# Gated GELU rebuilt on three shared in-place SBUF buffers, with paired output stores and reworked load, store and semaphore bookkeeping

A Trainium2 kernel in Tile, reviewed for correctness before it was run.

## The reference

~~~python
import numpy as np
from scipy.special import erf
def setup_inputs():
    batch, seq, dim = (32, 512, 2048)
    return {'x': np.random.randn(batch, seq, dim).astype(np.float32)}
def reference(x: np.ndarray) -> np.ndarray:
    half_dim = x.shape[-1] // 2
    x1, x2 = (x[..., :half_dim].copy(), x[..., half_dim:].copy())
    gelu_x1 = 0.5 * x1 * (1 + erf(x1 / np.sqrt(2)))
    return (gelu_x1 * x2).astype(np.float32)
import numpy as _np_drawn
_drawn = setup_inputs
def setup_inputs():
    _np_drawn.random.seed(182683824)
    return _drawn()
~~~

## The kernel before

This version passed the check below.

~~~python
from contextlib import ExitStack
import concourse.bass as bass
import concourse.tile as tile
from concourse import bass_utils, mybir
from concourse._compat import with_exitstack
GELU = mybir.ActivationFunctionType.Gelu
@with_exitstack
def kernel_body(
    ctx: ExitStack,
    tc: tile.TileContext,
    x: bass.AP,
    out: bass.AP,
):
    nc = tc.nc
    P = nc.NUM_PARTITIONS
    x_flat = x.flatten_outer_dims()
    out_flat = out.flatten_outer_dims()
    n_rows, dim = x_flat.shape
    half = dim // 2
    R = 8
    x_t = x_flat.rearrange("(n p r) d -> n p r d", p=P, r=R)
    o_t = out_flat.rearrange("(n p r) d -> n p r d", p=P, r=R)
    n_tiles = x_t.shape[0]
    x_bufs = [nc.alloc_sbuf_tensor(f"x{k}_tile", [P, R, dim], x.dtype) for k in range(2)]
    o_bufs = [nc.alloc_sbuf_tensor(f"o{k}_tile", [P, R, half], out.dtype) for k in range(2)]
    first = [nc.alloc_semaphore(f"first{j}") for j in range(2)]
    ready = [nc.alloc_semaphore(f"ready{k}") for k in range(2)]
    gelu_done = nc.alloc_semaphore("gelu_done")
    mul_done = nc.alloc_semaphore("mul_done")
    tail_stored = nc.alloc_semaphore("tail_stored")
    opened = nc.alloc_semaphore("opened")
    scrap = nc.alloc_sbuf_tensor("scrap_tile", [8, 128], x.dtype)
    n = {sem.name: 0 for sem in [*first, *ready, gelu_done, mul_done, tail_stored, opened]}
    def counted(ins, sem, by):
        ins.then_inc(sem, by)
        n[sem.name] += by
    def load(i, rows, sem):
        ins = nc.sync.dma_start(out=x_bufs[i % 2][:, rows, :], in_=x_t[i][:, rows, :])
        counted(ins, sem, 16)
        return ins
    def store(queue, i, rows, sem):
        queue.wait_ge(mul_done, n[mul_done.name])
        counted(
            queue.dma_start(out=o_t[i][:, rows, :], in_=o_bufs[i % 2][:, rows, :]), sem, 16
        )
    opening = nc.scalar.dma_start(out=scrap[:, :], in_=x_t[0][:8, 0, :128])
    counted(opening, opened, 16)
    for ins in (
        opening,
        load(0, slice(0, 4), first[0]),
        load(0, slice(4, 8), first[1]),
        load(1, slice(0, 8), ready[1]),
    ):
        tc.no_tile_sem_insts.add(ins.ins.name)
    tc.close()
    tc.compile()
    for i in range(n_tiles):
        k = i % 2
        last = i == n_tiles - 1
        pieces = i == 0 or last
        steps = ((0, 2), (2, 4), (4, 8)) if pieces else ((0, 5), (5, 8))
        for lo, hi in steps:
            rows = slice(lo, hi)
            if i == 0 and lo % 4 == 0:
                nc.scalar.wait_ge(first[lo // 4], 16)
            elif lo == 0:
                nc.scalar.wait_ge(ready[k], n[ready[k].name])
            counted(
                nc.scalar.activation(
                    out=o_bufs[k][:, rows, :], in_=x_bufs[k][:, rows, :half], func=GELU
                ),
                gelu_done,
                1,
            )
            nc.vector.wait_ge(gelu_done, n[gelu_done.name])
            counted(
                nc.vector.tensor_mul(
                    out=o_bufs[k][:, rows, :],
                    in0=o_bufs[k][:, rows, :],
                    in1=x_bufs[k][:, rows, half:],
                ),
                mul_done,
                1,
            )
            if pieces and hi % 4 == 0:
                if last:
                    store(nc.sync, i, slice(hi - 4, hi), tail_stored)
                else:
                    store(nc.scalar, i, slice(hi - 4, hi), ready[k])
        if not pieces:
            if i == n_tiles - 2:
                store(nc.sync, i, slice(0, R), tail_stored)
            else:
                store(nc.scalar, i, slice(0, R), ready[k])
        if i + 2 < n_tiles:
            nc.sync.wait_ge(mul_done, n[mul_done.name])
            load(i + 2, slice(0, R), ready[k])
    nc.scalar.wait_ge(opened, 16)
    nc.scalar.drain()
    for sem in (*first, *ready, opened):
        nc.scalar.sem_clear(sem)
    nc.vector.drain()
    nc.vector.sem_clear(gelu_done)
    nc.sync.sem_clear(mul_done)
    nc.sync.wait_ge(tail_stored, n[tail_stored.name]).then_inc(
        tail_stored, -n[tail_stored.name]
    )
_INS = ['x']
_OUTS = [((32, 512, 1024), 'float32')]
def kernel(**inputs):
    import numpy as _np
    import concourse.bacc as _bacc
    import concourse.tile as _tile
    from concourse import mybir as _mybir
    from concourse.bass_utils import run_bass_kernel_spmd as _run
    nc = _bacc.Bacc("TRN2", target_bir_lowering=False, num_devices=1)
    arrays, args = {}, []
    for name in _INS:
        a = _np.ascontiguousarray(inputs[name])
        if a.dtype.kind in "iu":
            a = a.astype(_np.int64)
        arrays[f"in_{name}_dram"] = a
        args.append(nc.dram_tensor(f"in_{name}_dram", a.shape, _mybir.dt.from_np(a.dtype), kind="ExternalInput").ap())
    for i, (shape, dtype) in enumerate(_OUTS):
        dt = _mybir.dt.from_np(_np.dtype(dtype))
        args.append(nc.dram_tensor(f"out_{i}_dram", shape, dt, kind="ExternalOutput").ap())
    with _tile.TileContext(nc) as tc:
        kernel_body(tc, *args)
    r = _run(nc, [arrays], core_ids=[0])
    got = tuple(r.results[0][f"out_{i}_dram"] for i in range(len(_OUTS)))
    return got[0]
~~~

## The change

The separate input and output buffers give way to three 64 KiB-per-partition buffers. Each holds a whole input tile as interleaved half-rows, and products are packed back into rows that have already been consumed. An even tile writes its result to the low eight slots of its own buffer and the following odd tile fills the high eight. Tiles 2 to 13 can then leave as one contiguous store per pair. Three loaded buffers also let an extra tile be fetched ahead, with `mul_done` and the `ready` semaphores ordering reuse of the buffers.

~~~diff
--- before.py
+++ after.py
@@ -17,15 +17,27 @@
     out_flat = out.flatten_outer_dims()
     n_rows, dim = x_flat.shape
     half = dim // 2
     R = 8
-    x_t = x_flat.rearrange("(n p r) d -> n p r d", p=P, r=R)
-    o_t = out_flat.rearrange("(n p r) d -> n p r d", p=P, r=R)
-    n_tiles = x_t.shape[0]
-    x_bufs = [nc.alloc_sbuf_tensor(f"x{k}_tile", [P, R, dim], x.dtype) for k in range(2)]
-    o_bufs = [nc.alloc_sbuf_tensor(f"o{k}_tile", [P, R, half], out.dtype) for k in range(2)]
+    n_tiles = n_rows // (P * R)
+    PAIRED = range(2, n_tiles - 2)
+    def rows_of(flat, i):
+        if i in PAIRED:
+            first = (i - i % 2) * P * R
+            block = flat[first : first + 2 * P * R, :]
+            return block.rearrange("(p r) d -> p r d", p=P)[:, (i % 2) * R : (i % 2 + 1) * R, :]
+        return flat[i * P * R : (i + 1) * P * R, :].rearrange("(p r) d -> p r d", p=P)
+    bufs = [nc.alloc_sbuf_tensor(f"m{k}_tile", [P, 2 * R, half], x.dtype) for k in range(3)]
+    def buf_of(i):
+        return 1 if i % 2 else i % 4
+    def x_rows(i, lo, hi, part):
+        pairs = bufs[buf_of(i)][:, 2 * lo : 2 * hi, :].rearrange("p (r two) d -> p r two d", two=2)
+        return pairs[:, :, part, :]
+    def out_rows(i, lo, hi):
+        at = (i % 2) * R
+        return bufs[buf_of(i - i % 2)][:, at + lo : at + hi, :]
     first = [nc.alloc_semaphore(f"first{j}") for j in range(2)]
-    ready = [nc.alloc_semaphore(f"ready{k}") for k in range(2)]
+    ready = [nc.alloc_semaphore(f"ready{k}") for k in range(3)]
     gelu_done = nc.alloc_semaphore("gelu_done")
     mul_done = nc.alloc_semaphore("mul_done")
     tail_stored = nc.alloc_semaphore("tail_stored")
     opened = nc.alloc_semaphore("opened")
@@ -33,69 +45,80 @@
     n = {sem.name: 0 for sem in [*first, *ready, gelu_done, mul_done, tail_stored, opened]}
     def counted(ins, sem, by):
         ins.then_inc(sem, by)
         n[sem.name] += by
-    def load(i, rows, sem):
-        ins = nc.sync.dma_start(out=x_bufs[i % 2][:, rows, :], in_=x_t[i][:, rows, :])
+    def load(i, lo, hi, sem):
+        pairs = bufs[buf_of(i)][:, 2 * lo : 2 * hi, :].rearrange("p (r two) d -> p r (two d)", two=2)
+        ins = nc.sync.dma_start(out=pairs, in_=rows_of(x_flat, i)[:, lo:hi, :])
         counted(ins, sem, 16)
         return ins
-    def store(queue, i, rows, sem):
+    def store(queue, i, lo, hi, sem):
         queue.wait_ge(mul_done, n[mul_done.name])
         counted(
-            queue.dma_start(out=o_t[i][:, rows, :], in_=o_bufs[i % 2][:, rows, :]), sem, 16
+            queue.dma_start(out=rows_of(out_flat, i)[:, lo:hi, :], in_=out_rows(i, lo, hi)),
+            sem,
+            16,
         )
-    opening = nc.scalar.dma_start(out=scrap[:, :], in_=x_t[0][:8, 0, :128])
+    def store_pair(queue, i, sem):
+        queue.wait_ge(mul_done, n[mul_done.name])
+        base = (i - 1) * P * R
+        both = out_flat[base : base + 2 * P * R, :].rearrange("(p r) d -> p r d", p=P)
+        counted(queue.dma_start(out=both, in_=bufs[buf_of(i - 1)][:, :, :]), sem, 16)
+    opening = nc.scalar.dma_start(out=scrap[:, :], in_=x_flat[:8, :128])
     counted(opening, opened, 16)
     for ins in (
         opening,
-        load(0, slice(0, 4), first[0]),
-        load(0, slice(4, 8), first[1]),
-        load(1, slice(0, 8), ready[1]),
+        load(0, 0, 4, first[0]),
+        load(0, 4, 8, first[1]),
+        load(1, 0, 8, ready[1]),
+        load(2, 0, 8, ready[2]),
     ):
         tc.no_tile_sem_insts.add(ins.ins.name)
     tc.close()
     tc.compile()
     for i in range(n_tiles):
-        k = i % 2
+        k = buf_of(i)
         last = i == n_tiles - 1
         pieces = i == 0 or last
         steps = ((0, 2), (2, 4), (4, 8)) if pieces else ((0, 5), (5, 8))
         for lo, hi in steps:
-            rows = slice(lo, hi)
             if i == 0 and lo % 4 == 0:
                 nc.scalar.wait_ge(first[lo // 4], 16)
             elif lo == 0:
                 nc.scalar.wait_ge(ready[k], n[ready[k].name])
             counted(
-                nc.scalar.activation(
-                    out=o_bufs[k][:, rows, :], in_=x_bufs[k][:, rows, :half], func=GELU
-                ),
+                nc.scalar.activation(out=x_rows(i, lo, hi, 0), in_=x_rows(i, lo, hi, 0), func=GELU),
                 gelu_done,
                 1,
             )
             nc.vector.wait_ge(gelu_done, n[gelu_done.name])
             counted(
                 nc.vector.tensor_mul(
-                    out=o_bufs[k][:, rows, :],
-                    in0=o_bufs[k][:, rows, :],
-                    in1=x_bufs[k][:, rows, half:],
+                    out=out_rows(i, lo, hi),
+                    in0=x_rows(i, lo, hi, 0),
+                    in1=x_rows(i, lo, hi, 1),
                 ),
                 mul_done,
                 1,
             )
             if pieces and hi % 4 == 0:
                 if last:
-                    store(nc.sync, i, slice(hi - 4, hi), tail_stored)
+                    store(nc.sync, i, hi - 4, hi, tail_stored)
                 else:
-                    store(nc.scalar, i, slice(hi - 4, hi), ready[k])
-        if not pieces:
-            if i == n_tiles - 2:
-                store(nc.sync, i, slice(0, R), tail_stored)
-            else:
-                store(nc.scalar, i, slice(0, R), ready[k])
-        if i + 2 < n_tiles:
+                    store(nc.scalar, i, hi - 4, hi, ready[0])
+        if i == n_tiles - 2:
+            store(nc.sync, i, 0, R, tail_stored)
+        elif i == 1:
+            store(nc.scalar, i, 0, R, ready[0])
+        elif i % 2 and i in PAIRED:
+            store_pair(nc.scalar, i, ready[buf_of(i - 1)])
+        if i % 2 and i + 2 < n_tiles:
             nc.sync.wait_ge(mul_done, n[mul_done.name])
-            load(i + 2, slice(0, R), ready[k])
+            load(i + 2, 0, R, ready[1])
+            if i + 3 < n_tiles:
+                a = buf_of(i + 3)
+                nc.sync.wait_ge(ready[a], n[ready[a].name])
+                load(i + 3, 0, R, ready[a])
     nc.scalar.wait_ge(opened, 16)
     nc.scalar.drain()
     for sem in (*first, *ready, opened):
         nc.scalar.sem_clear(sem)
~~~

## The check

The check is the build for the chip, then a run in the instruction-level simulator with its race detector on. The run must end, and the outputs must be finite and agree with the reference within bounds. The ways it can end:

A. it passes
B. a data race: two accesses to the same memory (SBUF, PSUM or DRAM) that nothing orders, a PSUM bank conflict among them
C. a semaphore race: a wait that different increments can meet, or an increment or clear that is not ordered with a wait and can change what the wait sees
D. deadlock or hang: instructions wait on each other for ever, whether the build finds the cycle, the simulator stops, or the run times out
E. NaN or inf turns up in an output or on the way
F. wrong values: finite, but they differ from the reference by more than the check allows
G. a read of memory that was never written or still holds another tile's data, or an access out of bounds
H. the build refuses the kernel: no space, an operand or instruction that the hardware rules do not allow, or a check of the builder such as low-precision accumulation
I. the chip stops the program with an error

## The review, before the run

There are 16384 rows, so `n_tiles` is 16 and `PAIRED` is tiles 2 to 13. Odd tiles use buffer 1, tiles 0, 4, 8, 12 use buffer 0, and tiles 2, 6, 10, 14 use buffer 2.

**Space and layout.** Three buffers of 16×1024 fp32 take 192 KiB per partition, the same total as before. Row r lands in slots 2r and 2r+1, and `x_rows` reads exactly those. For pairs, `rows_of` gives each partition 16 consecutive rows, and `store_pair` writes slots 0..15 to the same rows. Tiles 0, 1, 14, 15 use the unpaired mapping on both sides. These are safe.

**Overlap inside one multiply.** For an even tile, `out_rows(i, 0, 5)` is slots 0..4 while the inputs are slots 0..9. Output slot r is written while slots 2r and 2r+1 are read, so an ascending stream never overwrites unread data. The Trainium skill's VectorE page gives `tensor_tensor` no two-port mode, so the halves are not streamed concurrently. Values hold.

**Multiply against earlier multiply.** Step (5,8) writes slots 5..7, which step (0,5) read. An odd tile writes slots 8..15, which the even tile's multiplies read. Only VectorE program order separates these, because the `gelu_done` wait does not include the previous multiply. They are write-after-read on one in-order engine, with no read-after-write. This should be accepted, with some residual risk.

**ACT against VectorE.** Each multiply waits on the cumulative `gelu_done`. The GELU of a later step touches slots disjoint from the running multiply: 10, 12, 14 against 0..9, and in tile 0, 4, 6 against 0..3. Safe.

**Loads into reused buffers.**
- Buffer 1 is reloaded after `nc.sync.wait_ge(mul_done, ...)` through the odd tile, and its product lives elsewhere. Safe.
- Buffers 0 and 2 also wait on `ready[a]`. For load 4 that is 48, the three stores of tiles 0 and 1. For load 6 it is 32, load 2 plus the pair store. Nothing else is in flight on those semaphores, so the waits demand full completion.
- No cycle: load i+2 is issued before SP blocks on the pair store, and ACT already holds the next even tile.

**Counts on `ready[0]`.**

| Event | Total |
|---|---|
| three stores, tiles 0 and 1 | 48 |
| load 4 | 64 |
| pair store 5 | 80 |
| load 8 | 96 |
| pair store 9 | 112 |
| load 12 | 128 |
| pair store 13 | 144 |

ACT waits for 128 at tile 12. After `store_pair(nc.scalar, i, ready[buf_of(i - 1)])` at i=13, the only later wait on this semaphore would be the one before load 16. That is skipped by `if i + 3 < n_tiles`. Tile 14 waits on `ready[2]` and tile 15 on `ready[1]`. Nobody waits for 144.

The tail then runs `nc.scalar.wait_ge(opened, 16)`, `nc.scalar.drain()` and `nc.scalar.sem_clear(sem)` over all of `ready`. ACT's drain waits for the engine, not for a DMA that it issued. The skill's DMA page says that only the full completion increment shows the data has landed. So the +16 of the last pair store has no order against the clear of `ready[0]`. It could land afterwards and leave the semaphore nonzero. Nor does anything hold the end of the program for output rows 12288 to 14335, since `tail_stored` covers tiles 14 and 15 only.

In the old code the store of tile 13 shared `ready[1]` with load 15, and ACT waited for the sum at tile 15. Three-buffer rotation removed that cover.

`ready[1]`, `ready[2]`, `first` and `opened` are all waited to their full counts before the clear. SP's waits on `ready` precede loads that ACT waits for. `mul_done` and `gelu_done` are cleared by engines that saw the last increments.

**Numerics.** The same GELU and fp32 product as before, and every element read has been loaded.

Least trusted place: the clear of `ready[0]` after the unwaited pair store of tiles 12 and 13. In simulated time that store probably finishes early, so only an ordering check would object.

A 0.15, B 0.13, C 0.64, D 0.02, E 0.01, F 0.02, G 0.01, H 0.02, I 0.00

Forecast: C

## The result

The version failed with a data race.

~~~text
RaceCondition: Single-core race (core 0)
WRITE(m0_tile) without proper synchronization with prior op READ(m0_tile) which is DVE instruction #1, but this WRITE is only synchronized with DVE instructions through #0.
Prior Instruction I-91 : DVE TensorTensor wait:S[gelu_done]>=1 out=[dt.float32@m0_tile_set:[[16384, 128], [1, 2048]]] in=[dt.float32@m0_tile_set:[[16384, 128], [2048, 2], [1, 1024]], dt.float32@m0_tile_set+1024:[[16384, 128], [2048, 2], [1, 1024]]] op=AluOpType.mult  update:S[mul_done]++1
Current Instruction I-94 : DVE TensorTensor wait:S[gelu_done]>=2 out=[dt.float32@m0_tile_set+2048:[[16384, 128], [1, 2048]]] in=[dt.float32@m0_tile_set+4096:[[16384, 128], [2048, 2], [1, 1024]], dt.float32@m0_tile_set+5120:[[16384, 128], [2048, 2], [1, 1024]]] op=AluOpType.mult  update:S[mul_done]++1
~~~

## The repair

A later version passed the same check. Against the failing version:

~~~diff
--- before.py
+++ after.py
@@ -90,6 +90,8 @@
                 gelu_done,
                 1,
             )
+            if n[mul_done.name]:
+                nc.vector.wait_ge(mul_done, n[mul_done.name])
             nc.vector.wait_ge(gelu_done, n[gelu_done.name])
             counted(
                 nc.vector.tensor_mul(
@@ -110,7 +112,7 @@
         elif i == 1:
             store(nc.scalar, i, 0, R, ready[0])
         elif i % 2 and i in PAIRED:
-            store_pair(nc.scalar, i, ready[buf_of(i - 1)])
+            store_pair(nc.scalar, i, ready[buf_of(i - 1)] if i + 3 < n_tiles else tail_stored)
         if i % 2 and i + 2 < n_tiles:
             nc.sync.wait_ge(mul_done, n[mul_done.name])
             load(i + 2, 0, R, ready[1])
~~~

## Which parts matter

Each of these was run through the same check:

- only the part of the repair at lines 93 to 93 (from `nc.vector.wait_ge(gelu_done, n[gelu_done.name])`) of the failing version: failed with a semaphore race ("SemaphoreRace: Activation (I-294) clears semaphore 102:ready0 from 144 to 0 but is not ordered after these increments of it, which may then land after it: /   Activation (I-259) (incremented it to 144)")
- only the part of the repair at lines 113 to 113 (from `store_pair(nc.scalar, i, ready[buf_of(i - 1)])`) of the failing version: failed with a data race, as before

## Why

**Faulting lines.** The fault is that one VectorE multiply overwrites slots that an earlier multiply reads, and no semaphore orders the two. It comes from packing products into the input buffer with `out=out_rows(i, lo, hi)`, while the only wait in front of the multiply is still `nc.vector.wait_ge(gelu_done, n[gelu_done.name])`.

**Trip i = 0.** The steps are (0,2), (2,4), (4,8), all in `m0_tile`, and one slot is 1024 elements.

| Multiply | Waits for | Reads slots | Writes slots |
|---|---|---|---|
| step (0,2), I-91 | `gelu_done` >= 1 | 0, 2 and 1, 3 | 0, 1 |
| step (2,4), I-94 | `gelu_done` >= 2 | 4, 6 and 5, 7 | 2, 3 |

I-94's output, `m0_tile_set+2048` with 2048 elements, is slots 2 and 3. I-91 reads slot 2 as its second row of `in0` and slot 3 as its second row of `in1`. This is a write after a read.

The wait of I-94 does not cover I-91. `gelu_done` is raised by the GELUs on ScalarE. The GELU of step (2,4) has no wait of its own: with `lo` equal to 2, neither `lo % 4 == 0` nor `lo == 0` holds. So `gelu_done` can reach 2 with the first multiply unfinished. That fits the message: the read is DVE instruction #1, and the write is synchronized only through #0. The detector does not count program order on VectorE as synchronization here.

The same pattern recurs later. A middle even tile's step (5,8) writes slots 5..7, which step (0,5) read. From tile 3 on, the odd tile writes slots 8..15, which the even tile's multiplies read. Two further overlaps are ordered: step (4,8) of tile 0 on slots 4..7, and tile 1 on slots 8..15. In both, ACT waits on `mul_done` for a store of tile 0 before it runs the GELU that the later multiply waits for.

The old kernel had no such pair. Within a tile each multiply touched only its own rows of `o_bufs` and `x_bufs`. Reuse two tiles later was ordered through `ready[k]`, whose store had waited on `mul_done`.

**First part of the repair.** `nc.vector.wait_ge(mul_done, n[mul_done.name])` is placed before each multiply once the count is nonzero. Since `n[mul_done.name]` counts every multiply issued so far, each one now waits for completion of all earlier ones. This is a real ordering, and it covers every pair listed above. It does not merely silence the check.

**Second part of the repair.** The change to `store_pair` has nothing to do with the data race: with that part alone, the run failed "with a data race, as before". It removes a second, independent fault. With the first part alone, the run failed because ACT "clears semaphore 102:ready0 from 144 to 0" without being ordered after the increment to 144.

By count, that increment belongs to the pair store of trip i = 13: 48 from tiles 0 and 1, then 16 each for load 4, pair 5, load 8, pair 9, load 12 and pair 13. ACT's last wait on `ready[0]` is for 128, at tile 12. The repair sends that store's increment to `tail_stored`, because `i + 3 < n_tiles` is false at 13. SP waits for the full count of `tail_stored` at the end, so this too is a cure. Both parts are needed to pass.

**Not settled.** No run shows whether the unordered multiplies ever produce a wrong value. No run shows whether narrower waits, only at overlapping steps, would pass.

## On a chip

The evidence does not settle whether the data race would do harm on a chip. The Trainium skill's VectorE page measures stale data between consecutive VectorE instructions only for a read after a write; here a later write follows an earlier read, and neither a skill page nor a run measures that case. The repair's wait removes the question.

## The review in hindsight

The review found this kind of overlap, though it did not list the reported pair in tile 0, and then dismissed it: "They are write-after-read on one in-order engine, with no read-after-write. This should be accepted, with some residual risk." It assumed that the race detector takes VectorE program order as an ordering, and no line was cited to close that.

The code gave grounds to doubt it. In the earlier version every overlapping pair of multiplies was ordered through `mul_done`, a store and `ready[k]`, so its pass never showed that program order suffices. In the new version the second GELU of tile 0 has no wait, so `gelu_done` >= 2 says nothing of the first multiply, as the review itself observed in general. With the suspicion open, B deserved far more than 0.13, and it arises at the second multiply of the program, long before the tail.

The forecast of C rested on a real fault. The table reaching 144 and the unordered clear of `ready[0]` are confirmed by the run with only the first repair part. That fault was simply not the first to be reported.

## What to carry to other kernels

When a change merges input and output into one buffer, list for every instruction the slots it writes that an earlier instruction on the same engine reads. Require a semaphore wait that includes that earlier instruction, or an explicit drain between the two: the runs here show that this race detector does not accept VectorE program order for a write after a read. When buffers rotate differently, recheck that the last increment of each semaphore is still waited for before its clear. If two faults stand in one change, the one met earlier in the program may hide the other.
